# A change to a kernel

A Trainium2 kernel in raw Bass. Each change is traced through the code before it is run; then its result is given, and at the end why.

## The inputs

From the reference program:

~~~python
D_MODEL = 1024
BATCH = 1
SEQ = 1024
DEPTH = 1
DEC_BATCH = 8
DEC_SEQ = 4
PAST_LEN = 8192
PAGE_SIZE = 128
D_A = D_MODEL // 2
H_A = 4
DK = D_A // H_A
DV = D_A // H_A
D_B = D_MODEL - D_A
POOL_WINDOWS = (2, 4, 8, 16)
POOL_GROUP = D_B // len(POOL_WINDOWS)
POOL_HIST = max(POOL_WINDOWS) - 1
D_MIX = D_A + D_B
D_IN = 4 * D_A + D_B
CHUNK = 64
N_EXPERTS = 32
TOP_K = 4
D_FF = 1024
SWIGLU_LIMIT = 7.0
SWIGLU_ALPHA = 1.702
EPS = 1e-6
kernel_name = "hymba_hgrn2_pool_moe_adaln_step"
_drawn_inputs = setup_inputs
def setup_inputs(seed: int = 0) -> dict:
    key = jax.random.key(seed)
    ks = jax.random.split(key, 24)
    f32 = jnp.float32
    nrm = lambda k, shp, s: jax.random.normal(k, shp, f32) * s
    return {
        "x_prompt": nrm(ks[0], (BATCH, SEQ, D_MODEL), 1.0),
        "x_sample": nrm(ks[1], (DEC_BATCH, DEC_SEQ, D_MODEL), 1.0),
        "state_hgrn": nrm(ks[2], (DEPTH, DEC_BATCH, H_A, DK, DV), 0.5),
        "state_pool": nrm(ks[3], (DEPTH, DEC_BATCH, POOL_HIST, D_B), 1.0),
        "c_prompt": nrm(ks[4], (BATCH, D_MODEL), 1.0),
        "c_sample": nrm(ks[5], (DEC_BATCH, D_MODEL), 1.0),
        "w_ada": nrm(ks[6], (DEPTH, D_MODEL, 6 * D_MODEL), 0.5 * D_MODEL ** -0.5),
        "b_ada": nrm(ks[7], (DEPTH, 6 * D_MODEL), 0.02),
        "norm1": 1.0 + nrm(ks[8], (DEPTH, D_MODEL), 0.02),
        "norm2": 1.0 + nrm(ks[9], (DEPTH, D_MODEL), 0.02),
        "w_in": nrm(ks[10], (DEPTH, D_MODEL, D_IN), D_MODEL ** -0.5),
        "lower_bounds": nrm(ks[11], (DEPTH + 1, D_A), 0.5),
        "hgrn_norm": 1.0 + nrm(ks[12], (DEPTH, H_A, DV), 0.02),
        "w_pool": nrm(ks[13], (DEPTH, len(POOL_WINDOWS), POOL_GROUP, POOL_GROUP), POOL_GROUP ** -0.5),
        "pool_scale": 1.0 + nrm(ks[14], (DEPTH, D_B), 0.1),
        "w_out": nrm(ks[15], (DEPTH, D_MIX, D_MODEL), D_MIX ** -0.5),
        "w_router": nrm(ks[16], (DEPTH, D_MODEL, N_EXPERTS), D_MODEL ** -0.5),
        "b_router": nrm(ks[17], (DEPTH, N_EXPERTS), 0.01),
        "w_gu": nrm(ks[18], (DEPTH, N_EXPERTS, D_MODEL, 2 * D_FF), D_MODEL ** -0.5),
        "b_gu": nrm(ks[19], (DEPTH, N_EXPERTS, 2 * D_FF), 0.02),
        "w_down": nrm(ks[20], (DEPTH, N_EXPERTS, D_FF, D_MODEL), D_FF ** -0.5),
        "b_down": nrm(ks[21], (DEPTH, N_EXPERTS, D_MODEL), 0.02),
        "final_norm": 1.0 + nrm(ks[22], (D_MODEL,), 0.02),
    }
def setup_inputs(seed=0):
    import zlib
    import numpy as np
    out = dict(_drawn_inputs(seed))
    spreads = {}
    factors = {'norm1': 3.156,
     'norm2': 3.0,
     'hgrn_norm': 5.531,
     'b_router': 20.056,
     'b_gu': 8.0,
     'b_down': 42.403,
     'final_norm': 7.897}
    for name, (base, spread) in spreads.items():
        noise = np.random.default_rng([zlib.crc32(name.encode()), seed]).standard_normal(out[name].shape)
        drawn = base * np.exp(spread * noise) if base else spread * noise
        out[name] = __import__('jax').numpy.asarray(drawn.astype(out[name].dtype))
    for name, factor in factors.items():
        out[name] = (out[name] * factor).astype(out[name].dtype)
    return out
~~~

## The kernel

This version passes the check below. Parts that the changes do not touch are left out, as marked.

~~~python
from contextlib import ExitStack
import concourse.bass as bass
from concourse import mybir
F32 = mybir.dt.float32
F32R = mybir.dt.float32r
I32 = mybir.dt.int32
U32 = mybir.dt.uint32
ALU = mybir.AluOpType
ACT = mybir.ActivationFunctionType
AX = mybir.AxisListType.X
P = 128
D = 1024
KT = D // P
H = 4
HW = H * P
D_IN = 4 * HW + HW
WINDOWS = (2, 4, 8, 16)
HIST = max(WINDOWS) - 1
NTOK = 1024
NB, TS = 8, 4
NS = NB * TS
TILES = NTOK // P
NT = NTOK + NS
NC = 1 + NB
MODS = 6
SH1, SC1, G1, SH2, SC2, G2 = range(MODS)
E = 32
TOPK = 4
FF = 1024
FT = FF // P
LIMIT = 7.0
ALPHA = 1.702
EPS = 1e-6
ITEM = 256
REGION = -(-NT // ITEM) * ITEM
SLOTS = E * REGION
ITEMS = E + NT * TOPK // ITEM
SIZES = (128, 144, 160, 176, 192, 224, 256)
IDLE = len(SIZES)
BLOCKS = (1, 2, 4, 8, 16, 32, 64)
BLOCKS_S = (1, 2)
class Signals(dict):
    def __init__(self, nc, phase):
        super().__init__()
        self.nc, self.phase = nc, phase
    def __missing__(self, name):
        self[name] = self.nc.alloc_semaphore(f"{self.phase}_{name}")
        return self[name]
    def clear(self):
        self.nc.clear_and_free_semaphores(list(self.values()))
        self.nc.all_engine_barrier()
def modulation(nc, a, scratch):
    NP = MODS * D // 512
    BUF = 3
    s = Signals(nc, "ada")
    with ExitStack() as ctx:
        def sb(name, shape, dt=F32):
            return ctx.enter_context(nc.sbuf_tensor(name, shape, dt))
# ... lines 59 to 66 left out
        pt = ctx.enter_context(nc.psum_tensor("pt", [P, 512], F32))
        pm = [ctx.enter_context(nc.psum_tensor(f"pm{j}", [P, 512], F32)) for j in range(BUF)]
# ... lines 69 to 71 left out
        def _(sp):
            sp.dma_start(c9[0:1, :], a["c_prompt"]).then_inc(s["c_in"], 16)
            sp.dma_start(c9[1:NC, :], a["c_sample"]).then_inc(s["c_in"], 16)
            with sp.Fori(0, NP // BUF) as i:
                for j in range(BUF):
                    sp.wait_ge(s[f"w_free{j}"], i + 1)
                    sp.wait_ge(s[f"mod_free{j}"], i + 1)
                    cols = bass.ds((i * BUF + j) * 512, 512)
                    sp.dma_start(wada[j][:, :, :], w_view[:, :, cols]).then_inc(s[f"w_in{j}"], 16)
                    sp.dma_start(bada[j][:, :], a["b_ada"][0:1, cols].broadcast_to([NC, 512])).then_inc(s[f"b_in{j}"], 16)
        @block.gpsimd
        def _(pool):
            pool.memset(ident[:, :], 0.0).then_inc(s["ident0"], 1)
            pool.wait_ge(s["ident0"], 1)
            pool.affine_select(out=ident[:, :], in_=ident[:, :], compare_op=ALU.not_equal, fill=1.0,
                               base=0, pattern=[[-1, P]], channel_multiplier=1).then_inc(s["ident"], 1)
            pool.memset(blank[:, :, 0], 0)
            pool.iota(blank[:, :, 1], [[1, SLOTS // P]], base=NT * TOPK, channel_multiplier=SLOTS // P).then_inc(s["blank"], 1)
            pool.wait_ge(s["blank"], 1)
            pool.dma_start(scratch["slots"].rearrange("(p n) c -> p n c", p=P), blank[:, :, :]).then_inc(s["list_out"], 16)
            pool.wait_ge(s["list_out"], 16)
# ... lines 93 to 111 left out
        def _(act):
            act.wait_ge(s["c_in"], 32)
            act.activation(sig[:, :], c9[:, :], ACT.Sigmoid).then_inc(s["c_sig"], 1)
            with act.Fori(0, NP // BUF) as i:
                for j in range(BUF):
                    act.wait_ge(s[f"mod{j}"], i + 1)
                    act.dma_start(scratch["mod"][:, bass.ds((i * BUF + j) * 512, 512)], modt[j][:, :]).then_inc(s[f"mod_out{j}"], 16)
            for j in range(BUF):
                act.wait_ge(s[f"mod_out{j}"], 16 * (NP // BUF) + 16)
# ... lines 121 to 137 left out
def mixing(nc, a, scratch, out, keep):
    s = Signals(nc, "mix")
    with ExitStack() as ctx:
        def sb(name, shape, dt=F32):
            return ctx.enter_context(nc.sbuf_tensor(name, shape, dt))
# ... lines 143 to 146 left out
        w_pool = sb("w_pool", [P, H, P])
# ... lines 148 to 171 left out
        f, q, k, lf, b, eb, qb, kend, dk = (sb(n, [P, HW]) for n in ("f", "q", "k", "lf", "b", "eb", "qb", "kend", "dk"))
        sgf, sgq = f, q
        v, gs = sb("v", [P, HW]), sb("gs", [P, HW])
        lev = [sb(f"lev{i}", [P, HW]) for i in range(2)]
        A = sb("A", [P, HW])
        S = sb("S", [P, HW])
# ... lines 178 to 181 left out
        pw1 = sb("pw1", [P, 5 * P])
# ... lines 183 to 206 left out
        pA, pB, pQ, pF, pV, pI, pG, pW = (ctx.enter_context(nc.psum_tensor(n, [P, 512], F32))
                                          for n in ("pA", "pB", "pQ", "pF", "pV", "pI", "pG", "pW"))
        flat_in = w_in[:, :, :].rearrange("p k n -> p (k n)")
        NBH = NB * H
# ... lines 211 to 223 left out
        def _(sp):
# ... lines 225 to 232 left out
            for j in range(5):
                sp.dma_start(w_in[:, :, j * HW:(j + 1) * HW],
                             a["w_in"][0].rearrange("(k p) n -> p k n", p=P)[:, :, j * HW:(j + 1) * HW]).then_inc(s["w_in"], 16)
            sp.dma_start(w_out[:, :, :], a["w_out"][0].rearrange("(k p) n -> p k n", p=P)).then_inc(s["w_in"], 16)
            sp.dma_start(w_pool[:, :, :], a["w_pool"][0].rearrange("g c d -> c g d")).then_inc(s["w_in"], 16)
            sp.dma_start(w_rt[:, :, :], a["w_router"][0].rearrange("(k p) n -> p k n", p=P)).then_inc(s["w_in"], 16)
            with sp.Fori(0, TILES) as t:
                sp.wait_ge(s["x_free"], t + 1)
                sp.dma_start(x[:, :], a["x_prompt"][0, bass.ds(t * P, P), :]).then_inc(s["x_in"], 16)
                sp.wait_ge(s["x1"], t + 1)
                sp.dma_start(scratch["x1"][bass.ds(t * P, P), :], x[:, :]).then_inc(s["x1_out"], 16)
                sp.wait_ge(s["h2"], t + 1)
                sp.dma_start(scratch["h2"][bass.ds(t * P, P), :], h[:, :]).then_inc(s["h2_out"], 16)
            sp.wait_ge(s["S"], TILES + 1)
            sp.dma_start(out["S_p"][0, 0].rearrange("h k v -> k h v"), S[:, :].rearrange("p (h v) -> p h v", h=H)).then_inc(s["st_out"], 16)
            sp.wait_ge(s["x_free"], TILES + 1)
            sp.wait_ge(s["h2_out"], 16 * (TILES + 1))
            sp.dma_start(x[0:NS, :], a["norm1"].broadcast_to([NS, D])).then_inc(s["rows_s"], 16)
            sp.dma_start(h[0:NS, :], a["norm2"].broadcast_to([NS, D])).then_inc(s["rows_s"], 16)
            for dst, m in adds:
                for j in range(NB):
                    sp.dma_start(dst[j * TS:(j + 1) * TS, :], mod[1 + j:2 + j, m * D:(m + 1) * D].broadcast_to([TS, D])).then_inc(s["rows_s"], 16)
            sp.wait_ge(s["rows_s_set"], 1)
            sp.dma_start(x[0:NS, :], a["x_sample"].rearrange("b t d -> (b t) d")).then_inc(s["x_in"], 16)
            sp.wait_ge(s["g_mm"], TILES + 1)
            sp.dma_start(S0, a["state_hgrn"][0].rearrange("b h k v -> k b h v")).then_inc(s["s0_in"], 16)
            sp.dma_start(hist, a["state_pool"][0].rearrange("b r c -> (b r) c")).then_inc(s["hist_in"], 16)
            sp.dma_start(out["H_s"][0, :, 0:HIST - TS, :], a["state_pool"][0, :, TS:HIST, :]).then_inc(s["st_out"], 16)
            sp.wait_ge(s["x1"], TILES + 1)
            sp.dma_start(scratch["x1"][NTOK:NT, :], x[0:NS, :]).then_inc(s["x1_out"], 16)
            sp.wait_ge(s["h2"], TILES + 1)
            sp.dma_start(scratch["h2"][NTOK:NT, :], h[0:NS, :]).then_inc(s["h2_out"], 16)
            sp.wait_ge(s["S_s"], NBH)
# ... lines 266 to 268 left out
            sp.wait_ge(s["tab_out"], 16)
            sp.wait_ge(s["st_out"], 16 * 3)
            sp.wait_ge(s["x1_out"], 16 * (TILES + 1))
            sp.wait_ge(s["h2_out"], 16 * (TILES + 2))
        def pe_tile(pe, t, T, G, blocks, sample):
            done = t + 1
            pe.wait_ge(s["h1"], done)
            for kt in range(KT):
                bank = (pA, pB)[kt // 4]
                last = pe.transpose(bank[:, (kt % 4) * T:(kt % 4 + 1) * T], h[0:T, kt * P:(kt + 1) * P], ident[0:T, 0:T])
            last.then_inc(s["hT_ps"], 1)
            pe.wait_ge(s["hT_lo"], done)
            pe.wait_ge(s["hT_hi"], done)
# ... lines 282 to 316 left out
                                     xl[:, m * T:(m + 1) * T], start=True, stop=True)
                last.then_inc(s["lvl_mm"], 1)
            pe.wait_ge(s["kend"], done)
            for m in range(H):
                last = pe.transpose(pW[0:T, m * P:(m + 1) * P], kend[:, m * T:(m + 1) * T], ident[:, :])
            last.then_inc(s["kT_ps"], 1)
            pe.wait_ge(s["pool_d"], done)
            for m in range(H):
                last = pe.matmul(pV[:, m * T:(m + 1) * T], w_pool[:, m, :], pw1[:, m * T:(m + 1) * T], start=True, stop=True)
            last.then_inc(s["pool_mm"], 1)
            pe.wait_ge(s["v"], done)
            pe.wait_ge(s["qb"], done)
            pe.wait_ge(s["lvl"], base + len(blocks) + 1)
            if not sample:
                pe.wait_ge(s["S"], done)
                for m in range(H):
# ... lines 333 to 335 left out
                pe.wait_ge(s["kT"], done)
                pe.wait_ge(s["gs"], done)
                for m in range(H):
                    last = pe.matmul(pG[:, m * P:(m + 1) * P], kT[0:T, m * P:(m + 1) * P], v[0:T, m * P:(m + 1) * P], start=True, stop=True)
                last.then_inc(s["S_mm"], 1)
            else:
# ... lines 342 to 350 left out
                pe.wait_ge(s["Vz"], 1)
                pe.wait_ge(s["gs"], done)
                for j in range(NB):
                    bank = (pG, pF)[j % 2]
                    if j >= 2:
                        pe.wait_ge(s["S_s"], H * (j - 1))
                    for m in range(H):
                        last = pe.matmul(bank[:, m * P:(m + 1) * P], kT[0:T, m * P:(m + 1) * P], Vz[:, j, m * P:(m + 1) * P], start=True, stop=True)
                    last.then_inc(s["S_s_mm"], 1)
            pe.wait_ge(s["o"], done)
            for m in range(H):
                last = pe.transpose(pA[:, m * T:(m + 1) * T], o[0:T, m * P:(m + 1) * P], ident[0:T, 0:T])
            last.then_inc(s["oT_ps"], 1)
            pe.wait_ge(s["oT"], done)
            pe.wait_ge(s["pool_y"], done)
            for n, bank in enumerate((pW, pQ)):
# ... lines 367 to 371 left out
            for kt in range(KT):
                bank = (pA, pB)[kt // 4]
                last = pe.transpose(bank[:, (kt % 4) * T:(kt % 4 + 1) * T], h[0:T, kt * P:(kt + 1) * P], ident[0:T, 0:T])
            last.then_inc(s["h2T_ps"], 1)
            pe.wait_ge(s["h2T_lo"], done)
            pe.wait_ge(s["h2T_hi"], done)
# ... lines 378 to 381 left out
            pe.matmul(pV[0:T, 0:E], tri[0:T, 0:T], chosen[0:T, :], start=True, stop=True)
            pe.matmul(pV[:, E:2 * E], ones[0:T, :], chosen[0:T, :], start=True, stop=True).then_inc(s["rank_mm"], 1)
        LV = len(BLOCKS) + 1
        @block.tensor
        def _(pe):
# ... lines 387 to 391 left out
            with pe.Fori(0, TILES) as t:
                pe_tile(pe, t, P, P, BLOCKS, False)
            pe.wait_ge(s["rank_used"], TILES)
            for m in range(H):
                last = pe.transpose(pB[:, m * P:(m + 1) * P], vx[:, m, HIST:HIST + P], ident[:, :])
# ... lines 397 to 399 left out
        def act_norm(act, src, T, col, done, tag):
            act.activation(junk[0:T, :], src, ACT.Square,
                           accum_out=ss[0:T, col:col + 1]).then_inc(s["ss" + tag], 1)
            act.wait_ge(s["ss" + tag], done)
            act.activation(rs[0:T, col:col + 1], ss[0:T, col:col + 1], ACT.Ln, scale=1.0 / D, bias=eps[0:T, :]).then_inc(s["ln" + tag], 1)
            act.wait_ge(s["ln" + tag], done)
            act.activation(rs[0:T, col:col + 1], rs[0:T, col:col + 1], ACT.Exp, scale=-0.5).then_inc(s["r" + tag], 1)
        def act_tile(act, t, T, G, blocks, sample):
            done = t + 1
            n = H * T
            act.wait_ge(s["x_in"], 16 * done if isinstance(t, int) else t * 16 + 16)
            act_norm(act, x[0:T, :], T, 0, done, "1")
            act.wait_ge(s["hT_ps"], done)
            act.activation(hT[:, 0:4 * T], pA[:, 0:4 * T], ACT.Copy).then_inc(s["hT_lo"], 1)
            act.wait_ge(s["f_mm"], done)
            act.activation(sgf[:, 0:n], pF[:, 0:n], ACT.Sigmoid).then_inc(s["sgf"], 1)
            act.wait_ge(s["q_mm"], done)
            act.activation(sgq[:, 0:n], pQ[:, 0:n], ACT.Sigmoid).then_inc(s["sgq"], 1)
            act.wait_ge(s["v_mm"], done)
            if not sample:
                act.wait_ge(s["carried"], done)
                act.activation(vx[:, :, HIST:HIST + T], pV[:, 0:n].rearrange("p (h t) -> p h t", h=H), ACT.Copy).then_inc(s["vx"], 1)
            act.wait_ge(s["i_mm"], done)
            act.activation(v[0:T, :], pI[0:T, :], ACT.Copy).then_inc(s["v"], 1)
            act.wait_ge(s["g_mm"], done)
            act.activation(gs[0:T, :], pG[0:T, :], ACT.Sigmoid).then_inc(s["sgg"], 1)
            if sample:
                act.activation(vtc, pV[:, 0:n], ACT.Copy).then_inc(s["vtc"], 1)
                act.activation(vxs[:, :, :, HIST:HIST + TS], pV[:, 0:n].rearrange("p (h b t) -> p h b t", h=H, b=NB), ACT.Copy)
                act.wait_ge(s["hist_ps"], 1)
                act.activation(vxs[:, :, :, 0:HIST], pB[:, 0:H * NB * HIST].rearrange("p (h b t) -> p h b t", h=H, b=NB), ACT.Copy).then_inc(s["vx"], 1)
                act.wait_ge(s["vrow_s_ps"], 1)
                act.activation(junk[0:NS, 0:HW], pA[0:NS, :], ACT.Copy).then_inc(s["vrow_s"], 1)
                act.wait_ge(s["vrow_s"], 1)
                for j in range(NB):
                    act.dma_start(out["H_s"][0, j, HIST - TS:HIST, :], junk[j * TS:(j + 1) * TS, 0:HW]).then_inc(s["vrow_out"], 16)
                act.wait_ge(s["vrow_out"], 16 + 16 * NB)
            act.wait_ge(s["f"], done)
            act.activation(lf[:, 0:n], f[:, 0:n], ACT.Ln).then_inc(s["lf"], 1)
            act.wait_ge(s["b"], done)
            act.activation(eb[:, 0:n], b[:, 0:n], ACT.Exp).then_inc(s["eb"], 1)
            act.wait_ge(s["dk"], done)
            act.activation(dk[:, 0:n], dk[:, 0:n], ACT.Exp).then_inc(s["ek"], 1)
            level = t * (LV - 1)
            for i in range(len(blocks)):
                act.wait_ge(s["dlev"], level + i + 1)
                act.activation(lev[i % 2][:, 0:n], lev[i % 2][:, 0:n], ACT.Exp).then_inc(s["elev"], 1)
            act.wait_ge(s["kT_ps"], done)
            act.activation(kT[0:T, :], pW[0:T, :], ACT.Copy).then_inc(s["kT"], 1)
            act.wait_ge(s["o_mm"], done)
            for m in range(H):
                last = act.activation(junk[0:T, m * P:(m + 1) * P], pI[0:T, m * P:(m + 1) * P], ACT.Square,
                                      accum_out=ss[0:T, 2 + m:3 + m])
            last.then_inc(s["sso"], 1)
            act.wait_ge(s["sso"], done)
            act.activation(rs[0:T, 2:2 + H], ss[0:T, 2:2 + H], ACT.Ln, scale=1.0 / P, bias=eps[0:T, :]).then_inc(s["lno"], 1)
            act.wait_ge(s["lno"], done)
            act.activation(rs[0:T, 2:2 + H], rs[0:T, 2:2 + H], ACT.Exp, scale=-0.5).then_inc(s["ro"], 1)
            act.wait_ge(s["oT_ps"], done)
            act.activation(mixT[:, 0:n], pA[:, 0:n], ACT.Copy).then_inc(s["oT"], 1)
            act.wait_ge(s["x1"], done)
            act_norm(act, x[0:T, :], T, 1, done, "2")
            act.wait_ge(s["h2T_ps"], done)
            act.activation(hT[:, 0:4 * T], pA[:, 0:4 * T], ACT.Copy).then_inc(s["h2T_lo"], 1)
            act.wait_ge(s["nmax"], done)
            act.activation(sm[0:T, 1:5], top[0:T, 0:TOPK], ACT.Exp, bias=sm[0:T, 0:1], accum_out=sm[0:T, 5:6]).then_inc(s["etop"], 1)
        @block.scalar
        def _(act):
            act.wait_ge(s["lbd"], 1)
            act.activation(lb[:, :], lbd[:, :], ACT.Sigmoid).then_inc(s["lb"], 1)
            act.wait_ge(s["consts"], 1)
            with act.Fori(0, TILES) as t:
                act_tile(act, t, P, P, BLOCKS, False)
            act.wait_ge(s["vrow_ps"], 1)
            act.activation(junk[:, 0:HW], pB[:, :], ACT.Copy).then_inc(s["vrow"], 1)
            act.wait_ge(s["vrow"], 1)
            act.dma_start(out["H_p"][0, 0], junk[P - HIST:P, 0:HW]).then_inc(s["vrow_out"], 16)
            act.wait_ge(s["vrow_out"], 16)
            act_tile(act, TILES, NS, TS, BLOCKS_S, True)
        def halves(ap, B):
            w = ap.rearrange("p (j two c) -> p j two c", two=2, c=B)
            return w[:, :, 0, :], w[:, :, 1, :], w[:, :, 0, B - 1:B]
        def dve_tile(dve, t, T, G, blocks, sample):
            done = t + 1
            n = H * T
            dve.wait_ge(s["r1"], done)
            if not sample:
                dve.wait_ge(s["h2_out"], t * 16 + 16)
            dve.scalar_tensor_tensor(out=h[0:T, :], in0=x[0:T, :], scalar=rs[0:T, 0:1], in1=mul1[0:T, :], op0=ALU.mult, op1=ALU.mult).then_inc(s["h0"], 1)
            dve.wait_ge(s["h0"], done)
            dve.tensor_tensor(h[0:T, :], h[0:T, :], add1[0:T, :], ALU.add).then_inc(s["h1"], 1)
            dve.wait_ge(s["hT_ps"], done)
# ... lines 492 to 497 left out
            dve.tensor_tensor(q[:, 0:n], sgq[:, 0:n], pQ[:, 0:n], ALU.mult).then_inc(s["q"], 1)
            dve.wait_ge(s["lf"], done)
            rmask = reset_s if sample else reset
            dve.tensor_tensor_scan(b[:, 0:n], rmask[:, 0:n], lf[:, 0:n], 0.0, ALU.mult, ALU.add).then_inc(s["b"], 1)
            dve.wait_ge(s["b"], done)
            bg = b[:, 0:n].rearrange("p (g c) -> p g c", c=G)
            dve.tensor_tensor(dk[:, 0:n].rearrange("p (g c) -> p g c", c=G), bg[:, :, G - 1:G].broadcast_to([P, n // G, G]), bg, ALU.subtract).then_inc(s["dk"], 1)
            dve.wait_ge(s["sgg"], done)
            dve.tensor_tensor(gs[0:T, :], gs[0:T, :], pG[0:T, :], ALU.mult).then_inc(s["gs"], 1)
            base = t * LV
            def take(i):
                dve.wait_ge(s["lvl_mm"], base + i + 1)
                if i:
                    dve.wait_ge(s["lvl"], base + i)
                dve.sem_inc(s["met"], 1)
                mask = ident if i == 0 else masks[i - 1]
                dve.copy_predicated(A[0:T, 0:n].rearrange("p (h t) -> p h t", h=H),
                                    mask[0:T, 0:T].bitcast(I32).unsqueeze(1).broadcast_to([T, H, T]),
                                    (pQ if i == 0 else lvl_ps[i % 2])[0:T, 0:n].rearrange("p (h t) -> p h t", h=H)).then_inc(s["lvl"], 1)
# ... lines 517 to 524 left out
                    take(0)
                if i >= 2:
                    take(i - 1)
            take(len(blocks) - 1)
            take(len(blocks))
            if not sample:
                dve.wait_ge(s["S_mm"], done)
                for m in range(H):
                    last = dve.scalar_tensor_tensor(out=S[:, m * P:(m + 1) * P], in0=S[:, m * P:(m + 1) * P], scalar=eb[:, (m + 1) * T - 1:(m + 1) * T],
                                                    in1=pG[:, m * P:(m + 1) * P], op0=ALU.mult, op1=ALU.add)
                last.then_inc(s["S"], 1)
            dve.wait_ge(s["ro"], done)
            dve.wait_ge(s["gn"], done)
# ... lines 538 to 540 left out
            last.then_inc(s["o"], 1)
            dve.wait_ge(s["pool_mm"], done)
            for m in range(H):
                last = dve.tensor_scalar(mixT[:, n + m * T:n + (m + 1) * T], pV[:, m * T:(m + 1) * T], cols[:, 2 * H + m:2 * H + m + 1], None, ALU.mult)
# ... lines 545 to 562 left out
            dve.tensor_tensor(h[0:T, :], h[0:T, :], add2[0:T, :], ALU.add).then_inc(s["h2"], 1)
            dve.wait_ge(s["h2T_ps"], done)
            dve.tensor_copy(hT[:, 4 * T:8 * T], pB[:, 0:4 * T]).then_inc(s["h2T_hi"], 1)
            dve.wait_ge(s["router_mm"], done)
            dve.tensor_tensor(lg[0:T, :], pI[0:T, 0:E], b_rt[0:T, :], ALU.add).then_inc(s["lg"], 1)
            dve.wait_ge(s["lg"], done)
            dve.sem_inc(s["met"], 1)
# ... lines 570 to 594 left out
            dve.wait_ge(s["pd_kept"], done)
            dve.tensor_tensor(pos[0:T, :], pV[0:T, 0:E], slot0[0:T, :], ALU.add).then_inc(s["pos"], 1)
            dve.wait_ge(s["pos"], done)
            dve.tensor_tensor(hot[0:T, :].rearrange("p (c e) -> p c e", c=TOPK), hot[0:T, :].rearrange("p (c e) -> p c e", c=TOPK),
                              pos[0:T, :].unsqueeze(1).broadcast_to([T, TOPK, E]), ALU.mult).then_inc(s["hotpos"], 1)
            dve.tensor_tensor(slot0[:, :], slot0[:, :], pV[:, E:2 * E], ALU.add).then_inc(s["rank_used"], 1)
            dve.wait_ge(s["hotpos"], done)
            dve.tensor_reduce(slotf[0:T, :], hot[0:T, :].rearrange("p (c e) -> p c e", c=TOPK), AX, ALU.add).then_inc(s["slotf"], 1)
# ... lines 603 to 608 left out
        def _(dve):
# ... lines 610 to 623 left out
            dve.scalar_tensor_tensor(out=mul1[:, :], in0=mul1[:, :], scalar=1.0, in1=x[:, :], op0=ALU.add, op1=ALU.mult)
            dve.scalar_tensor_tensor(out=mul2[:, :], in0=mul2[:, :], scalar=1.0, in1=h[:, :], op0=ALU.add, op1=ALU.mult).then_inc(s["x_free"], 1)
            dve.wait_ge(s["x_free"], 1)
            dve.wait_ge(s["consts"], 1)
            with dve.Fori(0, TILES) as t:
                dve_tile(dve, t, P, P, BLOCKS, False)
                dve.wait_ge(s["x1_out"], t * 16 + 16)
                dve.sem_inc(s["x_free"], 1)
            dve.wait_ge(s["rows_s"], 16 * (2 + 5 * NB))
            dve.scalar_tensor_tensor(out=mul1[0:NS, :], in0=mul1[0:NS, :], scalar=1.0, in1=x[0:NS, :], op0=ALU.add, op1=ALU.mult)
            dve.scalar_tensor_tensor(out=mul2[0:NS, :], in0=mul2[0:NS, :], scalar=1.0, in1=h[0:NS, :], op0=ALU.add, op1=ALU.mult).then_inc(s["rows_s_set"], 1)
            dve.wait_ge(s["rows_s_set"], 1)
            dve.memset(A[0:NS, 0:H * NS], 0.0)
            dve_tile(dve, TILES, NS, TS, BLOCKS_S, True)
            M = ITEMS + 1
            dve.wait_ge(s["rank_used"], TILES + 1)
            cnt = pos
            dve.wait_ge(s["slotc"], TILES + 1)
            dve.tensor_tensor(cnt[:, :], slot0[:, :], region0[:, :], ALU.subtract).then_inc(s["im0"], 1)
            dve.wait_ge(s["im0"], 1)
# ... lines 644 to 685 left out
            dve.tensor_scalar(tab_f[:, 2:3], ic[0:M, 6:7], float(SLOTS - ITEM), None, ALU.min).then_inc(s["items"], 1)
        def pool_tile(pool, t, T, G, blocks, sample):
            done = t + 1
            n = H * T
            pool.wait_ge(s["f"], done)
            pool.sem_inc(s["met"], 1)
            pool.tensor_scalar(k[:, 0:n], f[:, 0:n], -1.0, 1.0, ALU.mult, ALU.add).then_inc(s["k"], 1)
            pool.wait_ge(s["q"], done)
            pool.wait_ge(s["eb"], done)
            pool.tensor_tensor(qb[:, 0:n], q[:, 0:n], eb[:, 0:n], ALU.mult).then_inc(s["qb"], 1)
            pool.wait_ge(s["ek"], done)
            pool.wait_ge(s["k"], done)
            pool.tensor_tensor(kend[:, 0:n], k[:, 0:n], dk[:, 0:n], ALU.mult).then_inc(s["kend"], 1)
            level = t * (LV - 1)
            for i, B in enumerate(blocks):
# ... lines 701 to 727 left out
            pool.tensor_tensor(pw1[:, 0:n].rearrange("p (h b t) -> p h b t", h=H, b=nb), wd[:, 0:n].rearrange("p (h b t) -> p h b t", h=H, b=nb),
                               src[:, :, :, HIST:HIST + tt], ALU.subtract).then_inc(s["pool_d"], 1)
            if not sample:
                pool.wait_ge(s["pool_d"], done)
                pool.sem_inc(s["met"], 1)
                for g, w in enumerate(WINDOWS):
                    last = pool.memset(icnt[:, g, :], 1.0 / w)
                last.then_inc(s["icnt"], 1)
                pool.wait_ge(s["icnt"], done)
            pool.wait_ge(s["gs"], done)
            pool.tensor_tensor(gs[0:T, :], gs[0:T, :], hnorm[0:T, :], ALU.mult).then_inc(s["gn"], 1)
            if sample:
                pool.wait_ge(s["g_mm"], done)
                pool.memset(Qz, 0.0).then_inc(s["Qz0"], 1)
                pool.wait_ge(s["Qz0"], 1)
# ... lines 743 to 752 left out
            pool.sem_inc(s["met"], 1)
# ... lines 754 to 759 left out
        def _(pool):
# ... lines 761 to 816 left out
            pool_tile(pool, TILES, NS, TS, BLOCKS_S, True)
            pool.wait_ge(s["listed"], 64 * (TILES + 1))
    s.clear()
def experts(nc, a, scratch):
    s = Signals(nc, "moe")
    UNITS, GU = FT + 4, FT
    PIECES, RAW = UNITS // 2, 3
    SPLIT, AHEAD, BANKS = 4, 3, 3
    FIRST = 0
    with ExitStack() as ctx:
        def sb(name, shape, dt=F32):
            return ctx.enter_context(nc.sbuf_tensor(name, shape, dt))
        def ps(name):
            return ctx.enter_context(nc.psum_tensor(name, [P, 512], F32))
# ... lines 831 to 852 left out
        def field(eng, i, c, top):
            return eng.value_load(table[0:1, bass.ds(i * 3 + c, 1)], min_val=0, max_val=top)
# ... lines 855 to 857 left out
                def choose(low, high):
                    if high - low == 1:
                        body(i, SIZES[low])
                        return
                    mid = (low + high) // 2
                    with eng.If(cls < mid):
                        choose(low, mid)
                    with eng.Else():
                        choose(mid, high)
                with eng.If(cls < IDLE):
                    choose(0, len(SIZES))
        def raw_unit(k):
            piece = raw[k // 2 % RAW]
            if k < GU:
                return piece[:, :, :, k % 2 * P:(k % 2 + 1) * P]
            return piece[:, k % 2, :, :].rearrange("p k (u n) -> p u k n", u=2)
# ... lines 874 to 877 left out
            def load(e, q):
                for u in range(2):
                    src = (gu_view[bass.ds(e, 1), u, :, :, q * 256:(q + 1) * 256] if q < GU // 2
                           else dn_view[bass.ds(e, 1), 2 * q - GU + u])
                    sp.dma_start(raw[q % RAW][:, u, :, :], src.rearrange("o p k n -> (o p) k n")).then_inc(s[f"raw{q % RAW}"], 16)
            def load_bias(e):
                sp.dma_start(brow[:, :], bgu_view[bass.ds(e, 1)].rearrange("o j p -> (o j) p")).then_inc(s["brow"], 16)
            def load_slots(item):
                first = field(sp, item, 2, SLOTS - ITEM)
                for m in range(2):
                    sp.dma_start(idx[:, m, :], scratch["slots"][bass.ds(first + m * P, P), :]).then_inc(s["idx"], 16)
# ... lines 889 to 910 left out
                        sp.sem_inc(s["met"], 1)
# ... lines 912 to 917 left out
            def gather(item, m):
                pool.wait_ge(s["idx"], item * 32 + 32)
                pool.sem_inc(s["met"], 1)
                pool.indirect_dma_start(xg[m][:, :], None, scratch["h2"][:, :],
                                        bass.IndirectOffsetOnAxis(ap=idx[:, m, 0:1], axis=0)).then_inc(s["xg"], 16)
# ... lines 923 to 927 left out
                        pool.sem_inc(s["met"], 1)
# ... lines 929 to 939 left out
                        pool.sem_inc(s["met"], 1)
# ... lines 941 to 946 left out
                pool.sem_inc(s["met"], 1)
# ... lines 948 to 954 left out
                    pool.sem_inc(s["met"], 1)
# ... lines 956 to 963 left out
            def transpose_rows(item, g):
                m, half = g // 2, g % 2
                if g == 0:
                    pe.wait_ge(s["xg"], item * 32 + 32)
                    if item is not FIRST:
                        pe.wait_ge(s["y0"], 2 * item - 1)
                        pe.wait_ge(s["y1"], 2 * item - 1)
                elif g > 1:
                    pe.wait_ge(s["xlo"], item * 4 + g - 1)
                for c in range(4):
                    last = pe.transpose(pt[half][:, c * P:(c + 1) * P], xg[m][:, (half * 4 + c) * P:(half * 4 + c + 1) * P], identm[:, :])
                last.then_inc(s["x_ps"], 1)
            def transpose_bias(item):
                pe.wait_ge(s["brow"], item * 16 + 16)
                pe.wait_ge(s["xlo"], item * 4 + 3)
                pe.sem_inc(s["met"], 1)
                pe.transpose(pt[0][:, 0:2 * FT], brow[:, :], identm[0:2 * FT, 0:2 * FT]).then_inc(s["bcol_ps"], 1)
            def product(k, u, kt, moving, n):
                bank, wh, wl = pz[k % BANKS][u], hi[k % SPLIT][:, u, kt, :], lo[k % SPLIT][:, u, kt, :]
                both = lambda: pe.matmul(bank[:, :, 0:n], wh, moving[:, kt, :, 0:n], start=(kt == 0), stop=(kt == KT - 1))
                if kt == 0:
                    both()
                last = pe.matmul(bank[:, 0, 0:n], wl, moving[:, kt, 0, 0:n], start=False, stop=False)
                return both() if kt else last
            def transpose_y(i, n, half):
                pe.wait_ge(s["read"], i * UNITS + GU + 2 * half + 2 + BANKS)
                pe.wait_ge(s["y0"], 2 * i + 2) if half else pe.wait_ge(s["bcol"], i + 2)
                pe.wait_ge(s["y1"], 2 * i + 2) if half else pe.wait_ge(s["xlo"], i * 4 + 8)
                for m, rows in enumerate((min(P, n), n - P)):
                    if rows > 0:
                        for c in range(4):
                            bank, at = (pt[m], c * P) if n > P else (pt[c // 2], c % 2 * P)
                            last = pe.transpose(bank[0:rows, at:at + P], yT[:, half * 4 + c, m * P:m * P + rows], identm[:, :])
                last.then_inc(s["y_ps"], 1)
# ... lines 998 to 1033 left out
        def _(act):
            def split_hi(i, k):
                kk = k % UNITS
                q = kk // 2
                act.wait_ge(s[f"raw{q % RAW}"], (i + k // UNITS) * 64 + q // RAW * 32 + 32)
                if k >= AHEAD:
                    act.wait_ge(s["unit_mm"], i * UNITS + k - AHEAD + 1)
                act.activation(hi[kk % SPLIT][:, :, :, :], raw_unit(kk), ACT.Copy).then_inc(s["hi"], 1)
            def rows_hi(item, g):
                m, half = g // 2, g % 2
                act.wait_ge(s["x_ps"], item * 4 + g + 1)
                act.activation(xs[:, half * 4:half * 4 + 4, 0, m * P:(m + 1) * P], pt[half][:, :].rearrange("p (k t) -> p k t", k=4), ACT.Copy).then_inc(s["xhi"], 1)
            def act_hi(i, n, j):
                act.wait_ge(s["act"], i * GU + j + 1)
                act.activation(acts[:, j, 0, 0:n], act1[j % 2][:, 0:n], ACT.Copy).then_inc(s["ahi"], 1)
            def y_out(i, n, half):
                act.wait_ge(s["y_ps"], 2 * i + half + 1)
                if half == 0:
                    act.wait_ge(s["y_free"], i + 1)
                w = 512 if n > P else 256
                act.activation(y[0][0:min(P, n), half * 512:half * 512 + w], pt[0][0:min(P, n), 0:w], ACT.Copy).then_inc(s["y0"], 1)
            def item(i, n):
                for k in range(UNITS):
# ... lines 1057 to 1076 left out
                    if k < GU:
                        act.wait_ge(s["gate"], i * GU + k + 1)
                        act.activation(sig[c][:, 0:n], gate[c][:, 0:n], ACT.Sigmoid, scale=ALPHA).then_inc(s["sig"], 1)
                    if k == GU - 1:
                        split_hi(i, k + AHEAD)
# ... lines 1082 to 1094 left out
            def split_lo(i, k):
                kk = k % UNITS
                dve.wait_ge(s["hi"], i * UNITS + k + 1)
                dve.tensor_tensor(lo[kk % SPLIT][:, :, :, :], raw_unit(kk), hi[kk % SPLIT][:, :, :, :].bitcast(F32), ALU.subtract).then_inc(s["lo"], 1)
            def rows_lo(item, g):
                m, half = g // 2, g % 2
                dve.wait_ge(s["xhi"], item * 4 + g + 1)
                def part(h):
                    return xs[:, half * 4:half * 4 + 4, h, m * P:(m + 1) * P]
                dve.tensor_tensor(part(1), pt[half][:, :].rearrange("p (k t) -> p k t", k=4), part(0).bitcast(F32), ALU.subtract).then_inc(s["xlo"], 1)
            def bias_cols(item):
                dve.wait_ge(s["bcol_ps"], item + 1)
                dve.tensor_copy(bcol[:, :], pt[0][:, 0:2 * FT]).then_inc(s["bcol"], 1)
                dve.wait_ge(s["bcol"], item + 1)
            def finish(i, n, j):
                dve.wait_ge(s["clip"], i * GU + j + 1)
                dve.wait_ge(s["glu"], i * GU + j + 1)
                dve.wait_ge(s["alo"], i * GU + j + 1)
                dve.scalar_tensor_tensor(out=act1[j % 2][:, 0:n], in0=up[j % 2][:, 0:n], scalar=1.0, in1=glu[j % 2][:, 0:n],
                                         op0=ALU.add, op1=ALU.mult).then_inc(s["act"], 1)
            def y_out(i, n, half):
                dve.wait_ge(s["y_ps"], 2 * i + half + 1)
                if half == 0:
                    dve.wait_ge(s["y_free"], i + 1)
                if n > P:
                    dve.tensor_copy(y[1][0:n - P, half * 512:(half + 1) * 512], pt[1][0:n - P, :]).then_inc(s["y1"], 1)
                else:
                    dve.tensor_copy(y[0][0:n, half * 512 + 256:(half + 1) * 512], pt[1][0:n, 0:256]).then_inc(s["y1"], 1)
# ... lines 1123 to 1159 left out
def combination(nc, a, scratch, out, keep):
    with ExitStack() as ctx:
        def sb(name, shape, dt=F32):
            return ctx.enter_context(nc.sbuf_tensor(name, shape, dt))
        def two(name, shape, dt=F32):
            return [sb(f"{name}{j}", shape, dt) for j in range(2)]
# ... lines 1166 to 1174 left out
        ppT = [ctx.enter_context(nc.psum_tensor(f"ppT{j}", [P, 512], F32)) for j in range(2)]
        pb = [[ctx.enter_context(nc.psum_tensor(f"pb{j}{c}", [P, 512], F32)) for c in range(2)] for j in range(2)]
        block = ctx.enter_context(nc.Block())
        PAIRS = TILES // 2
        def all_tiles(eng, body, T_last=NS):
            with eng.Fori(0, PAIRS) as i:
                for u in range(2):
                    body(i, u, P, i * 2 + u, False)
            body(PAIRS, 0, T_last, TILES, True)
        def pick(ap, t, T):
            return ap[0:T, t:t + 1, :] if isinstance(t, int) else ap[0:T, bass.ds(t, 1), :]
        @block.sync
        def _(sp):
# ... lines 1188 to 1191 left out
            sp.dma_start(bdown[:, :], a["b_down"][0]).then_inc(s["rows"], 16)
            def tile(i, u, T, t, sample):
                sp.wait_ge(s[f"sum{u}"], i + 1)
                rows = scratch["y"].rearrange("(t c) d -> t (c d)", c=TOPK)
                sp.dma_start(yk[u][0:T, :, :].rearrange("p c d -> p (c d)"), rows[NTOK:NT, :] if sample else rows[bass.ds(t * P, P), :]).then_inc(s[f"yk{u}"], 16)
                src = scratch["x1"][NTOK:NT, :] if sample else scratch["x1"][bass.ds(t * P, P), :]
                sp.dma_start(x1[u][0:T, :], src).then_inc(s[f"x1{u}"], 16)
            all_tiles(sp, tile)
        @block.gpsimd
        def _(pool):
            for u in range(2):
                pool.sem_inc(s[f"sum{u}"], 1)
            def tile(i, u, T, t, sample):
                g = gate2_s if sample else gate2
                pool.wait_ge(s["rows"], 16 * (NB + 3))
                pool.wait_ge(s[f"weighed{u}"], i + 1)
                pool.tensor_tensor(acc[u][0:T, :], acc[u][0:T, :], g[0:T, :], ALU.mult).then_inc(s[f"gated{u}"], 1)
                pool.wait_ge(s[f"gated{u}"], i + 1)
                pool.wait_ge(s[f"x1{u}"], i * 16 + 16)
                pool.tensor_tensor(acc[u][0:T, :], acc[u][0:T, :], x1[u][0:T, :], ALU.add).then_inc(s[f"sum{u}"], 1)
            all_tiles(pool, tile)
        @block.tensor
        def _(pe):
            pe.wait_ge(s["rows"], 16 * (NB + 3))
            def tile(i, u, T, t, sample):
                pe.wait_ge(s[f"picked{u}"], i + 1)
                pe.transpose(ppT[u][0:E, 0:T], pd[u][0:T, :], ident[0:T, 0:T]).then_inc(s[f"pT_ps{u}"], 1)
                pe.wait_ge(s[f"pT{u}"], i + 1)
                for c in range(2):
                    last = pe.matmul(pb[u][c][0:T, :], pT[u][:, 0:T], bdown[:, c * 512:(c + 1) * 512], start=True, stop=True)
                last.then_inc(s[f"bias{u}"], 1)
            all_tiles(pe, tile)
        @block.scalar
        def _(act):
            for u in range(2):
                act.sem_inc(s[f"out{u}"], 16)
            def tile(i, u, T, t, sample):
                act.wait_ge(s[f"pT_ps{u}"], i + 1)
                act.activation(pT[u][:, 0:T], ppT[u][0:E, 0:T], ACT.Copy).then_inc(s[f"pT{u}"], 1)
# ... lines 1231 to 1233 left out
                act.wait_ge(s[f"ss{u}"], i + 1)
                act.activation(r[u][0:T, :], ss[u][0:T, :], ACT.Ln, scale=1.0 / D, bias=eps[0:T, :]).then_inc(s[f"ln{u}"], 1)
                act.wait_ge(s[f"ln{u}"], i + 1)
                act.activation(r[u][0:T, :], r[u][0:T, :], ACT.Exp, scale=-0.5).then_inc(s[f"r{u}"], 1)
# ... lines 1238 to 1267 left out
def build(nc, a, out):
    def dram(name, shape, dt=F32):
        return nc.dram_tensor(name, shape, dt, kind="Internal").ap()
# ... lines 1271 to 1278 left out
    with ExitStack() as ctx:
        keep = {
            "probs": ctx.enter_context(nc.sbuf_tensor("probs", [P, TILES + 1, TOPK], F32)),
            "pdense": ctx.enter_context(nc.sbuf_tensor("pdense", [P, TILES + 1, E], F32)),
            "ident": ctx.enter_context(nc.sbuf_tensor("ident", [P, P], F32)),
# ... lines 1284 to 1288 left out
OUTPUTS = {
# ... lines 1290 to 1292 left out
def kernel(**inputs):
# ... lines 1294 to 1298 left out
    for name, value in inputs.items():
        arrays["in_" + name] = np.ascontiguousarray(value)
        a[name] = nc.dram_tensor("in_" + name, arrays["in_" + name].shape, F32, kind="ExternalInput").ap()
    out = {name: nc.dram_tensor("out_" + name, shape, F32, kind="ExternalOutput").ap() for name, shape in OUTPUTS.items()}
# ... lines 1303 to 1306 left out
~~~

## The check

Each version is built for the chip and then run in the instruction-level simulator with its race detector on. The run must end, and the outputs must be finite and agree with the reference within bounds. A version can fail by a data race, a semaphore race, a deadlock, NaN or inf, wrong values, a read of memory that it has not written, or a refusal by the build. The simulator fills memory that was never written with NaN and refuses most reads of bytes that still belong to an earlier tile.

## Change 1, to the kernel above

~~~diff
--- before.py
+++ after.py
@@ -236,16 +236,17 @@
             sp.dma_start(w_out[:, :, :], a["w_out"][0].rearrange("(k p) n -> p k n", p=P)).then_inc(s["w_in"], 16)
             sp.dma_start(w_pool[:, :, :], a["w_pool"][0].rearrange("g c d -> c g d")).then_inc(s["w_in"], 16)
             sp.dma_start(w_rt[:, :, :], a["w_router"][0].rearrange("(k p) n -> p k n", p=P)).then_inc(s["w_in"], 16)
+            sp.wait_ge(s["x_free"], 1)
             with sp.Fori(0, TILES) as t:
-                sp.wait_ge(s["x_free"], t + 1)
                 sp.dma_start(x[:, :], a["x_prompt"][0, bass.ds(t * P, P), :]).then_inc(s["x_in"], 16)
                 sp.wait_ge(s["x1"], t + 1)
                 sp.dma_start(scratch["x1"][bass.ds(t * P, P), :], x[:, :]).then_inc(s["x1_out"], 16)
                 sp.wait_ge(s["h2"], t + 1)
                 sp.dma_start(scratch["h2"][bass.ds(t * P, P), :], h[:, :]).then_inc(s["h2_out"], 16)
+                sp.wait_ge(s["x1_out"], t * 16 + 16)
+                sp.sem_inc(s["met"], 1)
             sp.wait_ge(s["S"], TILES + 1)
             sp.dma_start(out["S_p"][0, 0].rearrange("h k v -> k h v"), S[:, :].rearrange("p (h v) -> p h v", h=H)).then_inc(s["st_out"], 16)
-            sp.wait_ge(s["x_free"], TILES + 1)
             sp.wait_ge(s["h2_out"], 16 * (TILES + 1))
             sp.dma_start(x[0:NS, :], a["norm1"].broadcast_to([NS, D])).then_inc(s["rows_s"], 16)
             sp.dma_start(h[0:NS, :], a["norm2"].broadcast_to([NS, D])).then_inc(s["rows_s"], 16)
@@ -320,10 +321,6 @@
             for m in range(H):
                 last = pe.transpose(pW[0:T, m * P:(m + 1) * P], kend[:, m * T:(m + 1) * T], ident[:, :])
             last.then_inc(s["kT_ps"], 1)
-            pe.wait_ge(s["pool_d"], done)
-            for m in range(H):
-                last = pe.matmul(pV[:, m * T:(m + 1) * T], w_pool[:, m, :], pw1[:, m * T:(m + 1) * T], start=True, stop=True)
-            last.then_inc(s["pool_mm"], 1)
             pe.wait_ge(s["v"], done)
             pe.wait_ge(s["qb"], done)
             pe.wait_ge(s["lvl"], base + len(blocks) + 1)
@@ -357,6 +354,10 @@
                     for m in range(H):
                         last = pe.matmul(bank[:, m * P:(m + 1) * P], kT[0:T, m * P:(m + 1) * P], Vz[:, j, m * P:(m + 1) * P], start=True, stop=True)
                     last.then_inc(s["S_s_mm"], 1)
+            pe.wait_ge(s["pool_d"], done)
+            for m in range(H):
+                last = pe.matmul(pV[:, m * T:(m + 1) * T], w_pool[:, m, :], pw1[:, m * T:(m + 1) * T], start=True, stop=True)
+            last.then_inc(s["pool_mm"], 1)
             pe.wait_ge(s["o"], done)
             for m in range(H):
                 last = pe.transpose(pA[:, m * T:(m + 1) * T], o[0:T, m * P:(m + 1) * P], ident[0:T, 0:T])
@@ -407,6 +408,16 @@
         def act_tile(act, t, T, G, blocks, sample):
             done = t + 1
             n = H * T
+            def decays():
+                act.wait_ge(s["f"], done)
+                act.activation(lf[:, 0:n], f[:, 0:n], ACT.Ln).then_inc(s["lf"], 1)
+                act.wait_ge(s["b"], done)
+                act.activation(eb[:, 0:n], b[:, 0:n], ACT.Exp).then_inc(s["eb"], 1)
+                act.wait_ge(s["dk"], done)
+                act.activation(dk[:, 0:n], dk[:, 0:n], ACT.Exp).then_inc(s["ek"], 1)
+            def gates():
+                act.wait_ge(s["g_mm"], done)
+                act.activation(gs[0:T, :], pG[0:T, :], ACT.Sigmoid).then_inc(s["sgg"], 1)
             act.wait_ge(s["x_in"], 16 * done if isinstance(t, int) else t * 16 + 16)
             act_norm(act, x[0:T, :], T, 0, done, "1")
             act.wait_ge(s["hT_ps"], done)
@@ -415,15 +426,16 @@
             act.activation(sgf[:, 0:n], pF[:, 0:n], ACT.Sigmoid).then_inc(s["sgf"], 1)
             act.wait_ge(s["q_mm"], done)
             act.activation(sgq[:, 0:n], pQ[:, 0:n], ACT.Sigmoid).then_inc(s["sgq"], 1)
+            if not sample:
+                decays()
             act.wait_ge(s["v_mm"], done)
             if not sample:
                 act.wait_ge(s["carried"], done)
                 act.activation(vx[:, :, HIST:HIST + T], pV[:, 0:n].rearrange("p (h t) -> p h t", h=H), ACT.Copy).then_inc(s["vx"], 1)
             act.wait_ge(s["i_mm"], done)
             act.activation(v[0:T, :], pI[0:T, :], ACT.Copy).then_inc(s["v"], 1)
-            act.wait_ge(s["g_mm"], done)
-            act.activation(gs[0:T, :], pG[0:T, :], ACT.Sigmoid).then_inc(s["sgg"], 1)
             if sample:
+                gates()
                 act.activation(vtc, pV[:, 0:n], ACT.Copy).then_inc(s["vtc"], 1)
                 act.activation(vxs[:, :, :, HIST:HIST + TS], pV[:, 0:n].rearrange("p (h b t) -> p h b t", h=H, b=NB), ACT.Copy)
                 act.wait_ge(s["hist_ps"], 1)
@@ -434,18 +446,16 @@
                 for j in range(NB):
                     act.dma_start(out["H_s"][0, j, HIST - TS:HIST, :], junk[j * TS:(j + 1) * TS, 0:HW]).then_inc(s["vrow_out"], 16)
                 act.wait_ge(s["vrow_out"], 16 + 16 * NB)
-            act.wait_ge(s["f"], done)
-            act.activation(lf[:, 0:n], f[:, 0:n], ACT.Ln).then_inc(s["lf"], 1)
-            act.wait_ge(s["b"], done)
-            act.activation(eb[:, 0:n], b[:, 0:n], ACT.Exp).then_inc(s["eb"], 1)
-            act.wait_ge(s["dk"], done)
-            act.activation(dk[:, 0:n], dk[:, 0:n], ACT.Exp).then_inc(s["ek"], 1)
+            if sample:
+                decays()
             level = t * (LV - 1)
             for i in range(len(blocks)):
                 act.wait_ge(s["dlev"], level + i + 1)
                 act.activation(lev[i % 2][:, 0:n], lev[i % 2][:, 0:n], ACT.Exp).then_inc(s["elev"], 1)
             act.wait_ge(s["kT_ps"], done)
             act.activation(kT[0:T, :], pW[0:T, :], ACT.Copy).then_inc(s["kT"], 1)
+            if not sample:
+                gates()
             act.wait_ge(s["o_mm"], done)
             for m in range(H):
                 last = act.activation(junk[0:T, m * P:(m + 1) * P], pI[0:T, m * P:(m + 1) * P], ACT.Square,
@@ -482,6 +492,9 @@
         def dve_tile(dve, t, T, G, blocks, sample):
             done = t + 1
             n = H * T
+            def gates():
+                dve.wait_ge(s["sgg"], done)
+                dve.tensor_tensor(gs[0:T, :], gs[0:T, :], pG[0:T, :], ALU.mult).then_inc(s["gs"], 1)
             dve.wait_ge(s["r1"], done)
             if not sample:
                 dve.wait_ge(s["h2_out"], t * 16 + 16)
@@ -502,8 +515,8 @@
             dve.wait_ge(s["b"], done)
             bg = b[:, 0:n].rearrange("p (g c) -> p g c", c=G)
             dve.tensor_tensor(dk[:, 0:n].rearrange("p (g c) -> p g c", c=G), bg[:, :, G - 1:G].broadcast_to([P, n // G, G]), bg, ALU.subtract).then_inc(s["dk"], 1)
-            dve.wait_ge(s["sgg"], done)
-            dve.tensor_tensor(gs[0:T, :], gs[0:T, :], pG[0:T, :], ALU.mult).then_inc(s["gs"], 1)
+            if sample:
+                gates()
             base = t * LV
             def take(i):
                 dve.wait_ge(s["lvl_mm"], base + i + 1)
@@ -528,6 +541,7 @@
             take(len(blocks) - 1)
             take(len(blocks))
             if not sample:
+                gates()
                 dve.wait_ge(s["S_mm"], done)
                 for m in range(H):
                     last = dve.scalar_tensor_tensor(out=S[:, m * P:(m + 1) * P], in0=S[:, m * P:(m + 1) * P], scalar=eb[:, (m + 1) * T - 1:(m + 1) * T],
@@ -627,8 +641,6 @@
             dve.wait_ge(s["consts"], 1)
             with dve.Fori(0, TILES) as t:
                 dve_tile(dve, t, P, P, BLOCKS, False)
-                dve.wait_ge(s["x1_out"], t * 16 + 16)
-                dve.sem_inc(s["x_free"], 1)
             dve.wait_ge(s["rows_s"], 16 * (2 + 5 * NB))
             dve.scalar_tensor_tensor(out=mul1[0:NS, :], in0=mul1[0:NS, :], scalar=1.0, in1=x[0:NS, :], op0=ALU.add, op1=ALU.mult)
             dve.scalar_tensor_tensor(out=mul2[0:NS, :], in0=mul2[0:NS, :], scalar=1.0, in1=h[0:NS, :], op0=ALU.add, op1=ALU.mult).then_inc(s["rows_s_set"], 1)
~~~

### Trace

1. The diff, hunk by hunk.
- SP: the per-trip wait on `x_free` becomes one `sp.wait_ge(s["x_free"], 1)` before the loop. Each trip now ends with a wait on `x1_out` and an increment of `met`. The post-loop `sp.wait_ge(s["x_free"], TILES + 1)` goes. Buffers `x`, `h`.
- PE: the pool matmuls (`pw1`, `w_pool` into `pV`, `pool_mm`) move from before the `v` wait to after the state branch, for both tile kinds.
- ACT: `decays()` (`lf`, `eb`, `dk`) moves before the `v_mm` wait for prompt tiles. `gates()` (`gs` from `pG`) moves after the `kT` copy. The sample order stays.
- DVE: the gate product moves after the last `take` for prompt tiles. The sample order stays.
- DVE loop: the wait on `x1_out` and the increment of `x_free` go.

2. Reload of `x` inside the loop. With TILES = 8, trip t = 0 loads `x`, waits `x1` 1, stores, waits `h2` 1, stores `h`, and waits `x1_out` 16. Trip 1 then overwrites `x`. Can a reader remain? The store of `x` is complete at `x1_out` 16. ACT reads `x` in `act_norm(..., "2")`; the second normalisation that makes `h2` needs its result, though lines 545 to 562 are partly unseen. The printed last step reads only `h` and `add2` and increments `h2`. Trip 4 waits 80 and trip 7 waits 128, in step with the final `sp.wait_ge(s["x1_out"], 16 * (TILES + 1))`, 144 after nine tiles. The full count also means that the data has landed, as the Trainium skill's DMA page says. No fault shows for `x`.

3. Initial `x_free`. DVE increments it once after reading the norm rows from `x` and `h`. SP waits for 1 before the first prompt load, so the first trip keeps its order. The removed loop increment had no other printed waiter besides the two removed SP waits.

4. The removed post-loop wait. SP now passes `sp.wait_ge(s["S"], TILES + 1)`, starts the state store, passes `sp.wait_ge(s["h2_out"], 16 * (TILES + 1))`, and issues `sp.dma_start(h[0:NS, :], a["norm2"]...)`. Who may still be using `h[0:32]`?

5. In tile 7, DVE increments `h2` after its write of `h`. SP then stores `h` to DRAM. PE independently reads the same `h` in `pe.transpose(bank[...], h[0:T, kt * P:(kt + 1) * P], ...)`, eight times, and increments `h2T_ps`. The DRAM store and those eight reads are parallel consumers of one `h2`. `h2_out` reaching 144 shows that the store finished; it says nothing about PE.

6. Does another SP wait cover these reads? `S` at 9 comes from the state update, before the output projection. `x1` and `h2` at 8 precede the transposes. `x1_out` 128 is a store. None follows `h2T_ps`. The old path did: DVE waited `h2T_ps` at 8, copied `hT`, ran to the end of the tile and incremented `x_free` to 9, on which SP waited. That chain ran through both removed hunks. The `h2T` reads of tile 7 are therefore unordered with the SP write of `norm2` into partitions 0 to 31 of `h`. In earlier trips SP writes only `x`; the next write of `h` is by DVE after `h2T_ps`, so this exposure begins at the exit of the loop.

7. Do the other row loads share it? `x` is covered by step 2. The rows that `adds` names feed both norms and the residual; the destination list itself is unseen. `add2` is read by the very instruction that increments `h2`, and `add1` by the one that increments `h1`. No further fault is claimed there.

8. ACT order for prompt tiles. `decays()` waits `f`, `b`, `dk`. DVE makes `b` from `lf`, and `dk` from `b`, with no printed wait on `vx`, `v` or `sgg` between them. `f` itself is in lines 492 to 497, unseen. The old wait on `sgg` that stood after `dk` is out of the way. Nothing printed forms a cycle.

9. Late gates. `pG` is held until ACT and DVE finish. PE's printed rewrite of `pG` sits behind `pe.wait_ge(s["gs"], done)`. ACT reaches `gates()` after `kT_ps`; PE posts that before its `lvl` wait. DVE posts the last `lvl` before its own `gates()`, and PE then gets `gs` before `S_mm`. Pool needs `gs` only after `pool_d`. The banks of `lvl_ps` are unseen; the guard on `pG` stands only at the state product.

10. Prompt pool matmuls. They write `pV` after `pool_d`, and DVE waits `pool_mm` only after updating `S`, which needs just `S_mm`. PE posts `S_mm` first, so this closes for t = 0, 4 and 7.

11. Sample pool matmuls. At j = 2 PE waits `S_s` 4, and at j = 7 it waits 24, all before `pool_mm` 9. Who frees `pG`? GpSimd cannot access PSUM, as the Trainium skill's PSUM page states, and the printed `act_tile` has no such read, so DVE must do it. DVE waits `pool_mm` after `o`. Lines 538 to 540 have room for little more than the `o` product, so the drain of `S_s_mm` probably lies later, in lines left out. Then PE would wait for DVE and DVE for PE. That is a likely hang, though its deciding line is unseen, and it can arise only after the sample tile has begun.

12. Added neighbours. SP's `met` increment follows its `x1_out` wait; `met` has no printed waiter. Operand shapes and memories are unchanged, and no space is added.

13. Ranking. The lost order between PE's tile-7 reads of `h` and the `norm2` load rests wholly on printed lines, holds on every schedule as a missing edge, and comes before the sample tile's PE/DVE wait. The forecast is a data race on `h`, with the likely sample deadlock second.

Verdict before the run: it fails with a data race (chance of passing: 4 in 100).

### Result

The version failed with a data race.

~~~text
RaceCondition: Single-core race (core 0)
WRITE(h) without proper synchronization with prior op READ(h) which is PE instruction #1768, but this WRITE is only synchronized with PE instructions through #1767. The current op is SDMA packets on HWDGE queue of SP (qSPDynamicHW) engines 0,1,2,3,4,5,6,7,8,9,10,11,12,13,14,15 (#71 on engine 0).
Prior Instruction I-653 :  PE Matmult wait:S[mix_h2]>=R[PE_tmp_397] out=[dt.float32@pA_set:[[512, 128], [1, 128]]] in=[dt.float32@ident_set:[[128, 128], [1, 128]], dt.float32@h_set:[[1024, 128], [1, 128]]] start_tensor_calc=True stop_tensor_calc=True is_transpose=True tile_size=(128, 128) tile_position=(0, 0) 
Current Instruction I-326 :  SP DMACopy out=[dt.float32@h_set:[[1024, 32], [1, 1024]]] in=[dt.float32@in_norm2_set:[[0, 32], [1, 1024]]] queue=qSPDynamicHW mode=Copy oob_is_err=True cce_op=AluOpType.bypass single_packet=False ant_dge_precooked=True  update:S[mix_rows_s]+=16
~~~

## Trying a fix

Steps 5 and 6 found it: I-326 loads `norm2` into `h`, unordered after PE #1768 (I-653), a tile-7 transpose; SP needs `h2T_ps` at TILES. Step 11's sample cycle, `S_s` 4 against `pool_mm` 9, likely follows, so the sample pool matmuls return before the state products.

~~~diff
--- before.py
+++ after.py
@@ -249,4 +249,5 @@
             sp.dma_start(out["S_p"][0, 0].rearrange("h k v -> k h v"), S[:, :].rearrange("p (h v) -> p h v", h=H)).then_inc(s["st_out"], 16)
             sp.wait_ge(s["h2_out"], 16 * (TILES + 1))
+            sp.wait_ge(s["h2T_ps"], TILES)
             sp.dma_start(x[0:NS, :], a["norm1"].broadcast_to([NS, D])).then_inc(s["rows_s"], 16)
             sp.dma_start(h[0:NS, :], a["norm2"].broadcast_to([NS, D])).then_inc(s["rows_s"], 16)
@@ -322,4 +323,11 @@
                 last = pe.transpose(pW[0:T, m * P:(m + 1) * P], kend[:, m * T:(m + 1) * T], ident[:, :])
             last.then_inc(s["kT_ps"], 1)
+            def pool_product():
+                pe.wait_ge(s["pool_d"], done)
+                for m in range(H):
+                    last = pe.matmul(pV[:, m * T:(m + 1) * T], w_pool[:, m, :], pw1[:, m * T:(m + 1) * T], start=True, stop=True)
+                last.then_inc(s["pool_mm"], 1)
+            if sample:
+                pool_product()
             pe.wait_ge(s["v"], done)
             pe.wait_ge(s["qb"], done)
@@ -355,8 +363,6 @@
                         last = pe.matmul(bank[:, m * P:(m + 1) * P], kT[0:T, m * P:(m + 1) * P], Vz[:, j, m * P:(m + 1) * P], start=True, stop=True)
                     last.then_inc(s["S_s_mm"], 1)
-            pe.wait_ge(s["pool_d"], done)
-            for m in range(H):
-                last = pe.matmul(pV[:, m * T:(m + 1) * T], w_pool[:, m, :], pw1[:, m * T:(m + 1) * T], start=True, stop=True)
-            last.then_inc(s["pool_mm"], 1)
+            if not sample:
+                pool_product()
             pe.wait_ge(s["o"], done)
             for m in range(H):
~~~

PE raises `h2T_ps` once per tile on its last transpose, so a count of 8 puts all tile-7 reads of `h` before the `norm2` load; the ninth increment comes later on PE. The sample tile regains its old PE order, which breaks the likely cycle, while prompt tiles keep the late pool matmuls. No space is added. The remaining risk is a bank or row buffer in left-out lines that relied on the removed order. Chance of passing: 84 in 100.

The patched version passed the check.

The run confirms that the version with the SP wait and the two PE hunks passes; it was not run on a chip. The wait on `h2T_ps` cures the fault with a true edge. It also holds back the `norm1` load into `x`, which does not need it; the wait could stand just before the `norm2` load. The two PE hunks rest on left-out lines, were not tested alone, and give up the late pool matmuls of the sample tile.

## Why change 1 failed

A buffer may be rewritten only when every read of it is ordered before the write, for example by one signal or by a chain of them. A store's count covers the store and what was ordered before it, not a read that runs beside it. Before the change, `x_free` at 9 carried PE's reads to SP through DVE. The Trainium skill's TensorE page says that matmuls complete in program order, so the increment on the last of the eight transposes covers all of them. Nothing in the printed code orders the load after those reads on a chip either.

The trace in hindsight. Step 6 decided it, on the ground that step 5 laid. Recounted, `S` 9, `h2_out` 144, `x1_out` 128 and the old `x_free` 9 all hold.

Step 2 rested partly on left-out lines for the second normalisation, step 8 on those for `f`, step 9 on the banks of `lvl_ps`. Step 11's hang stays likely and unproved: its counts 4 and 24 are right, but the first run stopped at the race, and the patched version moved the sample pool matmuls back before the state products, so its pass does not show whether the changed order would have hung. The other steps agree with that pass but are not proved by it.

To carry over. When a change drops a wait, list every reader of each buffer that is rewritten after the place where the wait stood, the code after a loop included, and find the order that each of them still has. A store's completion count covers the store, not another engine that reads the same bytes after the same signal.
